# A change to a kernel

A Trainium2 kernel in raw Bass for eight cores. Each change is traced through the code before it is run; then its result is given, and at the end why.

## The inputs

From the reference program:

~~~python
D_MODEL = 2048
BATCH = 4
SEQ = 2048
DEPTH = 1
SSM_WIDTH = D_MODEL // 2
SSM_GROUP = 16
SSM_GROUPS = SSM_WIDTH // SSM_GROUP
SSM_STATE = 64
DT_MIN = 0.001
DT_MAX = 0.1
POOL_WIDTH = D_MODEL // 2
POOL_WINDOWS = (2, 4, 8, 16)
POOL_GROUP = POOL_WIDTH // len(POOL_WINDOWS)
N_BRANCH = 2
IN_WIDTH = SSM_WIDTH + POOL_WIDTH + N_BRANCH * D_MODEL
D_FF = 4 * D_MODEL
N_MOD = 6
LN_EPS = 1e-5
ALPHA = (2.0 * DEPTH) ** 0.25
BETA = (8.0 * DEPTH) ** -0.25
def setup_inputs(seed: int = 0) -> dict:
    key = jax.random.key(seed)
    ks = jax.random.split(key, 26)
    f32 = jnp.float32
    L = DEPTH
    def nrm(k, shape, scale):
        return jax.random.normal(k, shape, f32) * scale
    n_idx = jnp.arange(SSM_STATE, dtype=f32)
    return {
        'x': nrm(ks[0], (BATCH, SEQ, D_MODEL), 1.0),
        'c': nrm(ks[1], (BATCH, D_MODEL), 1.0),
        'w_ada': nrm(ks[2], (L, D_MODEL, N_MOD * D_MODEL), 0.5 * D_MODEL ** -0.5),
        'b_ada': nrm(ks[3], (L, N_MOD * D_MODEL), 0.02),
        'w_in': nrm(ks[4], (L, D_MODEL, IN_WIDTH), D_MODEL ** -0.5),
        'lam_re': -0.5 + nrm(ks[5], (L, SSM_GROUPS, SSM_STATE), 0.01),
        'lam_im': math.pi * n_idx + nrm(ks[6], (L, SSM_GROUPS, SSM_STATE), 0.01),
        'log_dt': jax.random.uniform(ks[7], (L, SSM_GROUPS), f32,
                                     math.log(DT_MIN), math.log(DT_MAX)),
        'ssm_b_re': nrm(ks[8], (L, SSM_GROUPS, SSM_STATE, SSM_GROUP), (2.0 * SSM_GROUP) ** -0.5),
        'ssm_b_im': nrm(ks[9], (L, SSM_GROUPS, SSM_STATE, SSM_GROUP), (2.0 * SSM_GROUP) ** -0.5),
        'ssm_c_re': nrm(ks[10], (L, SSM_GROUPS, SSM_GROUP, SSM_STATE), (2.0 * SSM_STATE) ** -0.5),
        'ssm_c_im': nrm(ks[11], (L, SSM_GROUPS, SSM_GROUP, SSM_STATE), (2.0 * SSM_STATE) ** -0.5),
        'ssm_d': nrm(ks[12], (L, SSM_WIDTH), 1.0),
        'w_glu_val': nrm(ks[13], (L, SSM_WIDTH, D_MODEL), BETA * SSM_WIDTH ** -0.5),
        'w_glu_gate': nrm(ks[14], (L, SSM_WIDTH, D_MODEL), SSM_WIDTH ** -0.5),
        'w_pool': nrm(ks[15], (L, len(POOL_WINDOWS), POOL_GROUP, POOL_GROUP), POOL_GROUP ** -0.5),
        'pool_scale': 1.0 + nrm(ks[16], (L, POOL_WIDTH), 0.1),
        'w_pool_out': nrm(ks[17], (L, POOL_WIDTH, D_MODEL), BETA * POOL_WIDTH ** -0.5),
        'w_out': nrm(ks[18], (L, D_MODEL, D_MODEL), BETA * D_MODEL ** -0.5),
        'ln1_g': 1.0 + nrm(ks[19], (L, D_MODEL), 0.02),
        'ln1_b': nrm(ks[20], (L, D_MODEL), 0.02),
        'w_ff1': nrm(ks[21], (L, D_MODEL, D_FF), D_MODEL ** -0.5),
        'w_ff2': nrm(ks[22], (L, D_FF, D_MODEL), BETA * D_FF ** -0.5),
        'ln2_g': 1.0 + nrm(ks[23], (L, D_MODEL), 0.02),
        'ln2_b': nrm(ks[24], (L, D_MODEL), 0.02),
    }
~~~

## The kernel

This version passes the check below. Parts that the changes do not touch are left out, as marked.

~~~python
import numpy as np
from contextlib import ExitStack
import concourse.bass as bass
import concourse.mybir as mybir
from concourse.bass_utils import run_bass_kernel_spmd
F32 = mybir.dt.float32
BF16 = mybir.dt.bfloat16
I32 = mybir.dt.int32
ALU = mybir.AluOpType
AF = mybir.ActivationFunctionType
AX = mybir.AxisListType
D = 2048
T = 1024
DFF = 8192
KB = 1024
ALPHA = float(2.0 ** 0.25)
EPS = 1e-5
TWO_PI = float(2.0 * np.pi)
SIN_SCALE = TWO_PI * 0.9999995
GELU_C = 1.5957691216057308
HALF_PI = float(np.pi / 2)
# ... lines 22 to 37 left out
def ff2_order(qd):
    return last_ff2_order() if qd == 3 else [(nb, j) for nb in range(4) for j in range(8)]
class Psum:
    def __init__(self):
# ... lines 42 to 49 stand in the diff
def psum_plan():
    p = Psum()
    p.claim("c")
    p.claim("lam")
    for i in range(4):
# ... lines 55 to 65 stand in the diff
                p.claim("trp", j, q)
        if j:
            for n2 in range(2):
# ... lines 69 to 84 left out
        for g2 in range(2):
# ... lines 86 to 174 left out
def build():
# ... lines 176 to 206 left out
    maskT_d = din("maskT", [128, 128])
    kvec_d = din("kvec", [128, 8])
# ... lines 209 to 214 left out
    with es:
        def sb(shape, dtype, name):
            return es.enter_context(nc.sbuf_tensor("s_" + name, list(shape), dtype))
        def sem(name):
            return es.enter_context(nc.semaphore(name))
        bank = [es.enter_context(nc.psum_tensor("bank%d" % i, [128, 512], F32)) for i in range(8)]
        ARENA = sb([128, 196 * 512], BF16, "arena")
        identf = sb([128, 128], F32, "identf")
        identb = sb([128, 128], BF16, "identb")
        flag = sb([128, 1], F32, "flag")
        crep = sb([128, 16, 128], BF16, "crep")
        modA = sb([128, 4, 16], F32, "modA")
        bcol = sb([128, 4, 16], F32, "bcol")
        sc1p = sb([128, 16], F32, "sc1p")
        G2 = sb([128, 16], F32, "G2")
# ... lines 230 to 235 stand in the diff
        xinit = sb([128, 2, 32], F32, "xinit")
        stat = sb([128, 2, 4, 6], F32, "stat")
        mv = sb([128, 8, 2], F32, "mv")
        rstd = sb([128, 8], F32, "rstd")
        nmr = sb([128, 8], F32, "nmr")
        sdv = sb([128, 8], F32, "sdv")
        bada = [sb([128, 512], F32, "bada%d" % i) for i in range(2)]
        bank_full = [sem("bank_full%d" % i) for i in range(8)]
        bank_free = [sem("bank_free%d" % i) for i in range(8)]
        c_ld = sem("c_ld")
        lam_ld = sem("lam_ld")
        bc_ld = [sem("bc_ld%d" % i) for i in range(4)]
        vec_ld = sem("vec_ld")
# ... lines 249 to 255 stand in the diff
        ln2_ld = sem("ln2_ld")
        out_st = sem("out_st")
        dve_step = sem("dve_step")
        small_rdy = sem("small_rdy")
# ... lines 260 to 270 stand in the diff
        std_rdy = sem("std_rdy")
        nbf_rdy = sem("nbf_rdy")
        xnmr_rdy = sem("xnmr_rdy")
# ... lines 274 to 292 left out
        def at_kb(off, n, dt):
            v = ARENA[:, off // 2:(off + n) // 2]
            return v.bitcast(dt) if dt != BF16 else v
        BIG, RB = 64 * KB, 152 * KB
        def carve(base, off, n, dt):
            return at_kb(base + off, n, dt)
        def fb(b):
            return bank[b][:]
        def bb(b):
            return bank[b].bitcast(BF16)[:]
        wb = [at_kb(o * KB, 16 * KB, BF16).rearrange("p (a b) -> p a b", a=16) for o in (0, 16, 168, 32, 128)]
        HTf = at_kb(32 * KB, 32 * KB, BF16)
        HT = HTf.rearrange("p (a b) -> p a b", a=16)
        small_f = lambda off, n: carve(BIG, off, n, F32)
        cT = small_f(0, 64)
        lll = small_f(128, 384)
# ... lines 309 to 315 stand in the diff
        LT = [small_f(16 * KB + 1024 * i, 1024).rearrange("p (g k) -> p g k", g=32) for i in range(8)]
        kang, kdec, msin, mcos, mag, magn, LTs, LTc = LT
        vst = [small_f(32 * KB + 512 * i, 512) for i in range(4)]
        dsm = small_f(34 * KB, 64)
        dst_ = small_f(34 * KB + 64, 512)
        bst = small_f(35 * KB, 512)
        maskT = small_f(36 * KB, 512)
        kvec = small_f(36 * KB + 512, 32)
        iota = small_f(37 * KB, 512)
        bcA = [carve(RB, 8 * KB * i, 8 * KB, F32) for i in range(4)]
        lamA = [carve(RB, 32 * KB + 512 * i, 512, F32) for i in range(3)]
        ld2 = carve(RB, 32 * KB + 1536, 8, F32)
        HT32 = HTf.bitcast(F32)
        T1 = carve(RB, 0, 2 * KB, F32).rearrange("p (g h) -> p g h", g=32)
        T2 = carve(RB, 2 * KB, 2 * KB, F32).rearrange("p (g h) -> p g h", g=32)
# ... lines 331 to 337 stand in the diff
        Cimn = carve(BIG, 80 * KB, 8 * KB, BF16).rearrange("p (g n) -> p g n", g=32)
        TC = carve(RB, 0, 16 * KB, F32).rearrange("p (g c) -> p g c", g=32)
# ... lines 340 to 363 stand in the diff
        upT = carve(BIG, 40 * KB, 33280, F32).rearrange("p (k j c) -> p k j c", k=8, j=8)
        pA = carve(BIG, 73 * KB, 4160, F32).rearrange("p (j c) -> p j c", j=8)
        pB = carve(BIG, 78 * KB, 4160, F32).rearrange("p (j c) -> p j c", j=8)
        rct = carve(BIG, 83 * KB, 4096, F32).rearrange("p (j c) -> p j c", j=8)
        pooledT = carve(RB, 0, 16 * KB, BF16).rearrange("p (k n) -> p k n", k=8)
        qsT = carve(BIG, 16 * KB, 16 * KB, BF16).rearrange("p (k n) -> p k n", k=8)
        merged = at_kb(128 * KB, 32 * KB, BF16).rearrange("p (j m c) -> p j m c", j=8, m=16)
        tmpA = at_kb(96 * KB, 16 * KB, F32).rearrange("p (m n) -> p m n", m=4)
        tmpB = at_kb(112 * KB, 16 * KB, F32).rearrange("p (m n) -> p m n", m=4)
        gate = [at_kb(160 * KB, 2 * KB, F32), at_kb(162 * KB, 2 * KB, F32)]
        mg1 = [at_kb((186 + 2 * i) * KB, 2 * KB, F32) for i in range(4)]
        mg2 = [at_kb(o * KB, 2 * KB, F32) for o in (164, 166, 184, 194)]
        xres = at_kb(64 * KB, 64 * KB, F32).rearrange("p (j d) -> p j d", j=8)
# ... lines 377 to 384 left out
        xpv = x_prev.rearrange("(c j) d -> c j d", j=8)
        xov = x_own.rearrange("(c j) d -> c j d", j=8)
        outv = out_d.rearrange("(c j) d -> c j d", j=8)
        def full(e, *key):
            b, n = at[key]
            e.wait_ge(bank_full[b], n + 1)
            return b
        def evicted(e, *keys):
            most = {}
            for key in keys:
                b, n = at[key]
                most[b] = max(most.get(b, 0), n + 1)
            for b in sorted(most):
                e.wait_ge(bank_free[b], most[b])
# ... lines 399 to 404 left out
        def pe_program(t):
            def claim(*key):
                b, n = at[key]
                if n:
                    t.wait_ge(bank_free[b], n)
                return b
            def group(key, n, lhs, rhs, cols=512):
# ... lines 412 to 414 left out
                i.then_inc(bank_full[b], 1)
# ... lines 416 to 419 left out
            def tr32(b, col0, in_ap, npart):
                return t.transpose(out=fb(b)[:, col0:col0 + npart], in_=in_ap, identity=identf[0:npart, 0:npart])
            def ada_columns(*name):
                w = weights(*name)
                b = claim(*name)
                for m in range(4):
                    for kc in range(16):
                        i = t.matmul(fb(b)[:, m:m + 1], lhsT=w[:, kc, m * 128:(m + 1) * 128], rhs=crep[:, kc, 0:1], start=(kc == 0), stop=(kc == 15))
                i.then_inc(bank_full[b], 1)
            def ada_row(*name):
                w = weights(*name)
                group(name, 16, lambda kc: crep[:, kc, :], lambda kc: w[:, kc, :])
# ... lines 432 to 438 stand in the diff
            t.wait_ge(small_rdy, 1)
            tr32(b, 64, lamA[2][0:32, :], 32).then_inc(bank_full[b], 1)
            for s in range(4):
# ... lines 442 to 449 left out
                i.then_inc(bank_full[b], 1)
            b = claim("vec")
            t.wait_ge(vec_ld, 16 * 6)
            tr32(b, 16, vst[1][0:16, :], 16)
            tr32(b, 32, vst[2][0:16, :], 16)
            tr32(b, 48, vst[3][0:8, :], 8)
            tr32(b, 128, bst[0:64, :], 64)
# ... lines 457 to 490 stand in the diff
                    for kk in range(16 // q):
                        kc = 16 // q * h + kk
                        i = t.transpose(out=bb(b)[:, kk * 128:(kk + 1) * 128], in_=src[:, kc * 128:(kc + 1) * 128], identity=identb[:])
                    i.then_inc(bank_full[b], 1)
            def u_rows(kind, j, h, w):
                for n2 in range(2):
                    group((kind, j, n2), 16, lambda kc: h[:, kc, :], lambda kc: w[n2][:, kc, :])
            def scan_in(kind, b8, U, tm):
                if b8 == 0:
                    evicted(t, *[("up" if kind == "p" else "uo", j, n2) for j in range(8) for n2 in range(2)])
                b = claim("ug" + kind, b8)
                for gi in range(8):
                    i = t.transpose(out=bb(b)[:, gi * 128:(gi + 1) * 128], in_=U[:, 8 * b8 + gi].rearrange("p i h -> p (i h)"), identity=identb[:])
                i.then_inc(bank_full[b], 1)
                evicted(t, ("ug" + kind, b8))
                for ri in range(2):
# ... lines 507 to 511 left out
                    i.then_inc(bank_full[b], 1)
            wu = [weights("wu", 0), weights("wu", 1)]
            for j in range(9):
                if j < 8:
                    t.wait_ge(nbf_rdy, j + 1)
# ... lines 517 to 524 left out
            for j in range(9):
                if j < 8:
                    t.wait_ge(nbf_rdy, 8 + j + 1)
# ... lines 528 to 532 left out
            for b8 in range(8):
                scan_in("o", b8, Uown, to)
                for g2 in range(2):
                    pr = slice(64 * g2, 64 * g2 + 64)
                    b = claim("xc", b8, g2)
                    t.wait_ge(x_rdy, b8 + 1)
                    for gi in range(4):
                        cols = slice(gi * 128, (gi + 1) * 128)
                        t.matmul(fb(b)[:, cols], lhsT=to.xre[pr, gi, :], rhs=Cre[pr, 4 * b8 + gi, :], start=True, stop=False)
                        i = t.matmul(fb(b)[:, cols], lhsT=to.xim[pr, gi, :], rhs=Cimn[pr, 4 * b8 + gi, :], start=False, stop=True)
                    i.then_inc(bank_full[b], 1)
# ... lines 544 to 546 left out
                    i.then_inc(bank_full[b], 1)
# ... lines 548 to 556 left out
                i.then_inc(bank_full[b], 1)
# ... lines 558 to 567 left out
            for gi in range(4):
                t.wait_ge(pooled_rdy, 2 * gi + 2)
# ... lines 570 to 597 left out
            def w_out_group(nb, j):
# ... lines 599 to 604 left out
                i.then_inc(bank_full[b], 1)
# ... lines 606 to 616 left out
            for qd in range(4):
# ... lines 618 to 625 left out
                for n, (nb, j) in enumerate(ff2_order(qd)):
# ... lines 627 to 632 left out
                    i.then_inc(bank_full[b], 1)
        def act_program(s):
            def trig(k, needs, **kw):
                if needs:
                    s.wait_ge(arg_rdy, needs)
                s.activation(**kw).then_inc(trig_rdy, 1)
            def small(out, in_, sem_):
                s.dma_start(out=out, in_=in_, allow_slow_non_contiguous=True).then_inc(sem_, 16)
# ... lines 641 to 647 left out
            small(bst[0:32, :], b_ada[0, 0:2 * D].rearrange("(r p) -> r p", p=128), vec_ld)
            small(bst[32:64, :], b_ada[0, 3 * D:5 * D].rearrange("(r p) -> r p", p=128), vec_ld)
            b = full(s, "c")
            s.activation(out=cact, in_=fb(b)[:, 0:16], func=AF.Silu).then_inc(bank_free[b], 1)
# ... lines 652 to 655 left out
            evicted(s, ("lam",))
            trig(0, 0, out=dt_t, in_=ldt, func=AF.Exp)
            trig(1, 1, out=m8[:], in_=a_t, func=AF.Exp, scale=8.0)
            trig(2, 2, out=magn, in_=kdec, func=AF.Exp, scale=-1.0)
            trig(3, 2, out=mag, in_=kdec, func=AF.Exp)
# ... lines 661 to 683 stand in the diff
                s.activation(out=sdv[:, j:j + 1], in_=mv[:, j, 1:2], func=AF.Sqrt, bias=EPS).then_inc(std_rdy, 1)
            def evict_transposes(kind, j, dst, scale, bias):
                for q in (0, 2):
                    b = full(s, kind, j, q)
                    for kk in range(4):
                        kc = 4 * q + kk
                        i = s.activation(out=dst(kc), in_=bb(b)[:, kk * 128:(kk + 1) * 128], func=AF.Identity, scale=scale[:, kc:kc + 1], bias=bias[:, kc:kc + 1])
                    i.then_inc(bank_free[b], 1)
            def modulated(kind, j, dst):
                b = full(s, kind, j, 0)
                for kc in range(8):
                    i = s.activation(out=dst(kc), in_=bb(b)[:, kc * 128:(kc + 1) * 128], func=AF.Identity, scale=sc1p[:, kc:kc + 1], bias=modA[:, 0, kc:kc + 1])
                i.then_inc(bank_free[b], 1)
            def normal(k, kind):
                j = k % 8
# ... lines 699 to 705 stand in the diff
            def evict_ug(kind, b8, tm):
                b = full(s, "ug" + kind, b8)
                if kind == "p" and b8:
# ... lines 709 to 711 left out
                s.activation(out=tm.ug.rearrange("p g c -> p (g c)"), in_=bb(b), func=AF.Copy).then_inc(bank_free[b], 1)
# ... lines 713 to 747 left out
            for b8 in range(8):
                evict_ug("o", b8, to)
                for g2 in range(2):
# ... lines 751 to 755 left out
                    s.activation(out=tmpC, in_=fb(b), func=AF.Copy).then_inc(bank_free[b], 1)
                    evicted(s, ("xc", b8, g2))
                    s.activation(out=sqb, in_=to.ysb, func=AF.Square).then_inc(sq_rdy, 1)
                    s.wait_ge(garg_rdy, q + 1)
                    s.activation(out=to.sg, in_=sqb, func=AF.Sigmoid, scale=GELU_C).then_inc(gsig_rdy, 1)
                b = full(s, "z", b8)
                s.activation(out=zT[:, b8, :], in_=bb(b), func=AF.Copy).then_inc(bank_free[b], 1)
            stage_end(s, 3, act_end)
            for k8 in range(8):
                for half in range(2):
                    b = full(s, "uq", k8, half)
                    s.activation(out=upT[:, k8, 4 * half:4 * half + 4, 2:130], in_=fb(b).rearrange("p (j c) -> p j c", j=4), func=AF.Copy).then_inc(bank_free[b], 1)
            for k8 in range(8):
                for half in range(2):
                    b = full(s, "pw", k8, half)
                    s.activation(out=qsT[:, k8, half * 512:(half + 1) * 512], in_=fb(b), func=AF.Identity, scale=pscale[:, k8:k8 + 1]).then_inc(bank_free[b], 1)
            def sigmoid(i, *key):
                b = full(s, *key)
                s.activation(out=gate[i % 2], in_=fb(b), func=AF.Sigmoid).then_inc(bank_free[b], 1)
            for mb in range(4):
# ... lines 776 to 789 left out
                for i in range(8):
                    b = full(s, "po", mb, i)
                    s.activation(out=tmpB[:, i // 2, (i % 2) * 512:(i % 2 + 1) * 512], in_=fb(b), func=AF.Copy).then_inc(bank_free[b], 1)
# ... lines 793 to 798 left out
            def normalise(j):
# ... lines 800 to 803 left out
                s.activation(out=nb2[j % 2], in_=xres[:, j, :], func=AF.Identity, scale=rstd[:, j:j + 1], bias=nmr[:, j:j + 1]).then_inc(norm_rdy, 1)
# ... lines 805 to 811 left out
            for qd in range(4):
                for i, (f, half) in enumerate(ff1_order(qd)):
# ... lines 814 to 817 left out
                    s.activation(out=rl[n % 2], in_=fb(b), func=AF.Relu).then_inc(bank_free[b], 1)
# ... lines 819 to 823 left out
            for j in range(8):
                deviation(24 + j)
                s.wait_ge(fshift_rdy, j + 1)
                s.activation(out=xres[:, j, :], in_=xres[:, j, :], func=AF.Identity, scale=rstd[:, j:j + 1], bias=nmr[:, j:j + 1]).then_inc(fact_rdy, 1)
        def dve_program(v):
# ... lines 829 to 834 left out
            def ada_columns_add(row, k, *name):
                b = full(v, *name)
                i = v.tensor_tensor(out=modA[:, row, 4 * k:4 * k + 4], in0=fb(b)[:, 0:4], in1=bcol[:, row, 4 * k:4 * k + 4], op=ALU.add)
                i.then_inc(bank_free[b], 1)
            def ada_row_add(n, dst, *name):
                b = full(v, *name)
                v.wait_ge(bada_ld[n % 2], 16 * (n // 2 + 1))
                v.tensor_tensor(out=dst, in0=fb(b), in1=bada[n % 2][:], op=ALU.add).then_inc(bank_free[b], 1)
            def dv(i):
                step(i)
# ... lines 845 to 851 stand in the diff
                v.tensor_copy(out=HT32[0:32, n * 2048:(n + 1) * 2048].rearrange("q (h g p) -> q h g p", h=16, g=2),
                              in_=bcA[n][0:32, :].rearrange("q (g p h) -> q h g p", g=2, p=64)).then_inc(permb_rdy, 1)
            b = full(v, "lam")
            v.tensor_copy(out=lll, in_=fb(b)[:, 0:96]).then_inc(bank_free[b], 1)
            evicted(v, ("c",))
            v.tensor_copy(out=crep[:], in_=cact.unsqueeze(2).broadcast_to([128, 16, 128])).then_inc(crep_rdy, 1)
            v.wait_ge(vec_ld, 16 * 6)
            v.tensor_copy(out=dst_[0:64, :].rearrange("q (i h) -> q i h", i=8), in_=dsm[0:64, :].unsqueeze(1).broadcast_to([64, 8, 16])).then_inc(small_rdy, 1)
            evicted(v, ("lam",))
            v.wait_ge(trig_rdy, 1)
            to_act(v.tensor_tensor(out=a_t, in0=lr, in1=dt_t, op=ALU.mult))
# ... lines 863 to 869 stand in the diff
            dv(v.tensor_tensor(out=kang, in0=b8(thn), in1=kv, op=ALU.mult))
            def less_whole(out, x, tmp, off):
                dv(v.tensor_scalar(out=tmp, in0=x, scalar1=off, scalar2=ROUND, op0=ALU.add, op1=ALU.add))
                to_act(v.scalar_tensor_tensor(out=out, in0=tmp, scalar=ROUND, in1=x, op0=ALU.subtract, op1=ALU.subtract))
            less_whole(msin, kang, msin, 0.0)
            less_whole(mcos, kang, mcos, 0.25)
            for n, dst in enumerate((bre, bim, Cq_re, Cq_im)):
                b = full(v, "perm", n)
                v.tensor_copy(out=dst, in_=fb(b).rearrange("p (h g) -> p g h", h=16)).then_inc(bank_free[b], 1)
            step(v.tensor_copy(out=identb[:], in_=identf[:]))
            evicted(v, *[("perm", n) for n in range(4)])
            dv(v.tensor_scalar(out=th8n[:], in0=thn, scalar1=8.0, scalar2=None, op0=ALU.mult))
            step(v.tensor_tensor(out=tA, in0=lr, in1=lr, op=ALU.mult))
            step(v.tensor_tensor(out=tB, in0=li, in1=li, op=ALU.mult))
            settled()
            dv(v.tensor_tensor(out=den, in0=tA, in1=tB, op=ALU.add))
            dv(v.reciprocal(out=rden, in_=den))
            v.wait_ge(trig_rdy, 6)
# ... lines 888 to 909 left out
            bk16 = lambda a: a.unsqueeze(3).broadcast_to([128, 32, 8, 16])
            bj8 = lambda a: a.unsqueeze(2).broadcast_to([128, 32, 8, 16])
# ... lines 912 to 915 left out
                settled()
                return v.tensor_tensor(out=v4(out), in0=P1, in1=P2, op=op)
            dv(half_product(Rm[0], bb_re, pre, bb_im, pim, ALU.subtract))
# ... lines 919 to 934 stand in the diff
            v.tensor_tensor(out=modA[:, 0:2, :], in0=modA[:, 0:2, :], in1=bcol[:, 0:2, :], op=ALU.add).then_inc(bank_free[b], 1)
            evicted(v, ("ada",), ("vec",))
            v.tensor_scalar(out=sc1p[:], in0=modA[:, 1, :], scalar1=1.0, scalar2=None, op0=ALU.add).then_inc(mod_rdy, 1)
            for g4 in range(16):
                b = full(v, "toep", g4)
                tg = Tsb.rearrange("p (q two) n -> p q two n", two=2)[:, (g4 // 2) * 4:(g4 // 2) * 4 + 4, g4 % 2, :]
                v.tensor_tensor(out=tg, in0=fb(b).rearrange("p (a b) -> p a b", a=4), in1=maskT.unsqueeze(1).broadcast_to([128, 4, 128]), op=ALU.mult).then_inc(bank_free[b], 1)
            def stats(k, rows):
                j = k % 8
                for q in range(4):
                    i = v.bn_stats(out=stat[:, 0, q, :], in_=rows[:, q * 512:(q + 1) * 512])
                step(i)
                deviation(k, 0)
            def deviation(k, half):
                j = k % 8
                settled()
                v.bn_aggr(out=mv[:, j, :], in_=stat[:, half].rearrange("p a b -> p (a b)")).then_inc(var_rdy, 1)
                v.wait_ge(std_rdy, k + 1)
                step(v.reciprocal(out=rstd[:, j:j + 1], in_=sdv[:, j:j + 1]))
# ... lines 954 to 962 stand in the diff
            def tile_factors(k):
                j = k % 8
                v.wait_ge(std_rdy, k + 1)
                step(v.reciprocal(out=rstd[:, j:j + 1], in_=sdv[:, j:j + 1]))
                settled()
                v.tensor_scalar(out=nmr[:, j:j + 1], in0=mv[:, j, 0:1], scalar1=rstd[:, j:j + 1], scalar2=-1.0, op0=ALU.mult, op1=ALU.mult).then_inc(xnmr_rdy, 1)
            def modulated(kind, j, dst):
                b = full(v, kind, j, 1)
                for kk in range(8):
                    i = v.tensor_scalar(out=dst(8 + kk), in0=bb(b)[:, kk * 128:(kk + 1) * 128], scalar1=sc1p[:, 8 + kk:9 + kk], scalar2=modA[:, 0, 8 + kk:9 + kk], op0=ALU.mult, op1=ALU.add)
                i.then_inc(bank_free[b], 1)
            def evict_transposes(kind, j, dst, scale, bias):
                for q in (1, 3):
                    b = full(v, kind, j, q)
                    for kk in range(4):
                        kc = 4 * q + kk
                        i = v.tensor_scalar(out=dst(kc), in0=bb(b)[:, kk * 128:(kk + 1) * 128], scalar1=scale[:, kc:kc + 1], scalar2=bias[:, kc:kc + 1], op0=ALU.mult, op1=ALU.add)
                    i.then_inc(bank_free[b], 1)
            def evict_u(kind, j, U):
                b = full(v, kind, j, 1)
                v.tensor_copy(out=U[:, 32:64, j, :], in_=fb(b).rearrange("p (g h) -> p g h", g=32)).then_inc(bank_free[b], 1)
            def scan(kind, b8, tm):
# ... lines 985 to 997 left out
                v.tensor_tensor(out=tm.t1, in0=s_im, in1=tcd, op=ALU.mult).then_inc(bank_free[b_im], 1)
                v.tensor_tensor(out=tm.t2, in0=s_re, in1=tsd, op=ALU.mult).then_inc(bank_free[b_re], 1)
# ... lines 1000 to 1016 left out
                if kind == "p":
# ... lines 1018 to 1027 left out
                    step(v.tensor_tensor(out=xinit[:, 1, gqs], in0=s1, in1=s2, op=ALU.add))
                    settled()
                    return
                tcr, tsr = TC[:, gqs, :], TS[:, gqs, :]
# ... lines 1032 to 1036 left out
                    full(v, "xc", b8 - 1, 1)
                step(v.tensor_tensor(out=tm.xre, in0=tm.t1, in1=tm.t2, op=ALU.subtract))
                settled()
                step(v.tensor_tensor(out=tm.t1, in0=tcr, in1=wi, op=ALU.mult))
# ... lines 1041 to 1046 stand in the diff
            v.wait_ge(mod_rdy, 1)
            for j in range(8):
                if j + 2 < 8:
                    tile_stats(j + 2)
                if j >= 2:
                    full(v, "up", j - 2, 1)
                    v.wait_ge(tail_rdy, j - 1)
# ... lines 1054 to 1059 stand in the diff
            for b8 in range(8):
                scan("p", b8, tp)
            stage_end(v, 1, dve_end)
            for k in (8, 9):
                tile_stats(k)
                tile_factors(k)
            for j in range(8):
                if j + 2 < 8:
                    tile_stats(8 + j + 2)
                modulated("tro", j, lambda kc: HT[:, kc, j * 128:(j + 1) * 128])
# ... lines 1070 to 1075 left out
            for b8 in range(8):
                scan("o", b8, to)
                for g2 in range(2):
# ... lines 1079 to 1081 left out
                    v.tensor_tensor(out=to.ysb, in0=fb(b), in1=tmpC, op=ALU.add).then_inc(bank_free[b], 1)
# ... lines 1083 to 1085 left out
                    v.tensor_tensor(out=sqb, in0=sqb, in1=to.ysb, op=ALU.mult).then_inc(garg_rdy, 1)
# ... lines 1087 to 1089 left out
                    v.tensor_tensor(out=to.zt[:, :, :, g2, :].rearrange("p j q h -> p q j h"), in0=to.sg.rearrange("p (q j h) -> p q j h", q=4, j=8),
                                    in1=to.ysb.rearrange("p (q j h) -> p q j h", q=4, j=8), op=ALU.mult).then_inc(z_rdy, 1)
# ... lines 1092 to 1100 left out
            for k8 in range(8):
                b = full(v, "ut", k8)
                v.tensor_scalar(out=upT[:, k8, :, 0:2], in0=fb(b)[:, 0:16].rearrange("p (j c) -> p j c", j=8), scalar1=flag[:, 0:1], scalar2=None, op0=ALU.mult).then_inc(bank_free[b], 1)
            for gi in range(4):
                for a in range(2):
# ... lines 1106 to 1121 left out
                    v.wait_ge(rct_ld, 16 * (gi + 1))
# ... lines 1123 to 1126 left out
            for mb in range(4):
                cell = lambda tile, i: tile[:, i // 2, (i % 2) * 512:(i % 2 + 1) * 512]
                for i in range(8):
                    b = full(v, "val", mb, i)
                    evicted(v, ("gate", mb, i))
                    v.tensor_tensor(out=cell(tmpA, i), in0=fb(b), in1=gate[i % 2], op=ALU.mult).then_inc(bank_free[b], 1)
# ... lines 1133 to 1136 left out
                for i in range(8):
# ... lines 1138 to 1141 left out
                    v.tensor_tensor(out=merged[:, half, 4 * mb + i // 2, :], in0=gate[i % 2].rearrange("p (j c) -> p j c", j=4),
                                    in1=cell(tmpA, i).rearrange("p (j c) -> p j c", j=4), op=ALU.add).then_inc(merged_rdy, 1)
# ... lines 1144 to 1151 left out
            v.tensor_tensor(out=G2[:], in0=G2[:], in1=lnA[:, 0, :], op=ALU.mult).then_inc(g2b2_rdy, 1)
            v.wait_ge(g2b2_rdy, 1)
            def residual_add(n, nb, j):
# ... lines 1155 to 1158 left out
                v.tensor_tensor(out=tq[n % 4], in0=fb(b), in1=mg1[nb], op=ALU.mult).then_inc(bank_free[b], 1)
                evicted(v, ("wo", nb, j))
                step(v.scalar_tensor_tensor(out=xres[:, j, ns], in0=xres[:, j, ns], scalar=ALPHA, in1=tq[n % 4], op0=ALU.mult, op1=ALU.add))
            def norm_part(j):
                settled()
                stats(16 + j, xres[:, j, :])
                v.tensor_scalar(out=nmr[:, j:j + 1], in0=mv[:, j, 0:1], scalar1=rstd[:, j:j + 1], scalar2=-1.0, op0=ALU.mult, op1=ALU.mult).then_inc(lnmr_rdy, 1)
# ... lines 1166 to 1178 left out
            def second_residual(j):
# ... lines 1180 to 1185 left out
                v.scalar_tensor_tensor(out=xres[:, j, :], in0=ln1[1], scalar=ALPHA, in1=xres[:, j, :], op0=ALU.mult, op1=ALU.add).then_inc(res_rdy, 1)
            def mlp_add(n, qd, nb, j):
                ns = slice(nb * 512, (nb + 1) * 512)
                b = full(v, "f2", qd, nb, j)
                v.tensor_tensor(out=tf[n % 4], in0=fb(b), in1=mg2[nb], op=ALU.mult).then_inc(bank_free[b], 1)
# ... lines 1191 to 1216 left out
            def last_norm(j):
                deviation(24 + j, j % 2)
                v.tensor_scalar(out=nmr[:, j:j + 1], in0=mv[:, j, 0:1], scalar1=rstd[:, j:j + 1], scalar2=-1.0, op0=ALU.mult, op1=ALU.mult).then_inc(fshift_rdy, 1)
            def last_scale(j):
# ... lines 1221 to 1224 left out
                v.tensor_tensor(out=xres[:, j, :], in0=xres[:, j, :], in1=ln2[1], op=ALU.add).then_inc(fout_rdy, 1)
# ... lines 1226 to 1280 left out
        def sp_program(y):
            def small(out, in_, sem_):
                y.dma_start(out=out, in_=in_, allow_slow_non_contiguous=True).then_inc(sem_, 16)
            small(identf[:], identf_d, c_ld)
# ... lines 1285 to 1293 stand in the diff
            def bias(n, name, n0):
                if n >= 2:
# ... lines 1296 to 1304 stand in the diff
            stage_end(y, 3, None)
            for gi in range(4):
                if gi:
                    y.wait_ge(pooled_rdy, 2 * gi)
                y.dma_start(out=rct, in_=rc_d[gi:gi + 1, :].rearrange("o (j c) -> o j c", j=8).broadcast_to([128, 8, 128])).then_inc(rct_ld, 16)
            for k in range(4):
                bias(4 + k, ("g2", k), 5 * D + k * 512)
            for j in range(8):
# ... lines 1313 to 1318 left out
                y.dma_start(out=xres[:, j, :], in_=xov[:, j, :]).then_inc(xres_ld[j], 16)
            full(y, "wo", 1, 7)
            y.dma_start(out=ln1[0], in_=ln1_g.broadcast_to([128, D])).then_inc(ln1_ld, 16)
            y.dma_start(out=ln1[1], in_=ln1_b.broadcast_to([128, D])).then_inc(ln1_ld, 16)
# ... lines 1323 to 1325 left out
            y.dma_start(out=ln2[0], in_=ln2_g.broadcast_to([128, D])).then_inc(ln2_ld, 16)
            y.dma_start(out=ln2[1], in_=ln2_b.broadcast_to([128, D])).then_inc(ln2_ld, 16)
# ... lines 1328 to 1348 left out
def _consts(half):
    identf = np.eye(128, dtype=np.float32)
    ih = np.arange(128) // 16
    maskT = (ih[None, :] >= ih[:, None]).astype(np.float32)
    kvec = np.tile(np.arange(7, -1, -1, dtype=np.float32)[None, :], (128, 1))
# ... lines 1354 to 1357 left out
    return dict(identf=identf, maskT=maskT, kvec=kvec, iota=iota, rc=rc)
# ... lines 1359 to 1395 left out
~~~

## The check

Each version is built for the chip and then run in the instruction-level simulator with its race detector on. The run must end, and the outputs must be finite and agree with the reference within bounds. A version can fail by a data race, a semaphore race, a deadlock, NaN or inf, wrong values, a read of memory that it has not written, or a refusal by the build. The simulator fills memory that was never written with NaN and refuses most reads of bytes that still belong to an earlier tile.

## Change 1, to the kernel above

~~~diff
--- before.py
+++ after.py
@@ -42,8 +42,11 @@
         self.at = {}
         self.uses = [0] * 8
         self.turn = 0
+        self.skip = None
     def claim(self, *key):
         b = self.turn
+        if b == self.skip:
+            b = (b + 1) % 8
         self.turn = (b + 1) % 8
         self.at[key] = (b, self.uses[b])
         self.uses[b] += 1
@@ -55,11 +58,13 @@
         p.claim("perm", i)
     p.claim("vec")
     p.claim("ada")
+    p.skip = 7
     for r in range(2):
         for g8 in range(4):
             p.claim("minT", r, g8)
     for g4 in range(16):
         p.claim("toep", g4)
+    p.skip = None
     for j in range(9):
         if j < 8:
             for q in range(2):
@@ -230,6 +235,7 @@
         B2 = sb([128, 16], F32, "B2")
         lnA = sb([128, 2, 16], F32, "lnA")
         pscale = sb([128, 8], F32, "pscale")
+        dvec = sb([128, 64], F32, "dvec")
         th8n = sb([128, 32], F32, "th8n")
         m8 = sb([128, 32], F32, "m8")
         tail = sb([128, 16, 16], BF16, "tail")
@@ -249,7 +255,7 @@
         tab_ld = sem("tab_ld")
         w_ld = [sem("w_ld%d" % i) for i in range(5)]
         bada_ld = [sem("bada_ld0"), sem("bada_ld1")]
-        xt_ld = [sem("xt_ld0"), sem("xt_ld1")]
+        xt_ld = [sem("xt_ld%d" % i) for i in range(3)]
         rct_ld = sem("rct_ld")
         xres_ld = [sem("xres_ld%d" % j) for j in range(8)]
         ln1_ld = sem("ln1_ld")
@@ -260,11 +266,11 @@
         permb_rdy = sem("permb_rdy")
         permc_rdy = sem("permc_rdy")
         ada_read = sem("ada_read")
-        diag_rdy = sem("diag_rdy")
         crep_rdy = sem("crep_rdy")
         arg_rdy = sem("arg_rdy")
         trig_rdy = sem("trig_rdy")
         mats_rdy = sem("mats_rdy")
+        skip_rdy = sem("skip_rdy")
         mod_rdy = sem("mod_rdy")
         res_rdy = sem("res_rdy")
         var_rdy = sem("var_rdy")
@@ -309,7 +315,6 @@
         lr, li, ldt = [small_f(128 * i, 128) for i in (1, 2, 3)]
         g16 = lambda off: small_f(off, 2 * KB).rearrange("p (g h) -> p g h", g=32)
         bre, bim, Cq_re, Cq_im = [g16((1 + 2 * i) * KB) for i in range(4)]
-        dvec = small_f(35 * KB + 512, 256)
         cact = small_f(9 * KB + 256, 64)
         dt_t, a_t, th_t, abm1, abim, den, rden, fre, fim, tA, tB, thn = [small_f(10 * KB + 128 * i, 128) for i in range(12)]
         bb_re, bb_im = g16(12 * KB), g16(14 * KB)
@@ -331,7 +336,6 @@
         P1 = carve(RB, 0, 16 * KB, F32).rearrange("p (g k h) -> p g k h", g=32, k=8)
         P2 = carve(RB, 16 * KB, 16 * KB, F32).rearrange("p (g k h) -> p g k h", g=32, k=8)
         Rm = [HTf[:, 4096 * i:4096 * (i + 1)].rearrange("p (g n) -> p g n", g=32) for i in range(2)]
-        Dg = [small_f((16 + 2 * i) * KB, 2 * KB).rearrange("p (a b) -> p a b", a=4) for i in range(4)]
         MinT = carve(BIG, 40 * KB, 16 * KB, BF16).rearrange("p (g r m) -> p g r m", g=32, r=2)
         Tsb = carve(BIG, 56 * KB, 16 * KB, BF16).rearrange("p (g n) -> p g n", g=64)
         Cre = carve(BIG, 72 * KB, 8 * KB, BF16).rearrange("p (g n) -> p g n", g=32)
@@ -340,24 +344,24 @@
         TS = carve(RB, 16 * KB, 16 * KB, F32).rearrange("p (g c) -> p g c", g=32)
         turns = HTf[:, 8192:16384].bitcast(F32).rearrange("p (g c) -> p g c", g=32)
         whole = carve(BIG, 0, 16 * KB, F32).rearrange("p (g c) -> p g c", g=32)
-        xt = [at_kb(186 * KB, 8 * KB, F32), carve(BIG, 24 * KB, 8 * KB, F32)]
+        xt = [at_kb(186 * KB, 8 * KB, F32), carve(BIG, 24 * KB, 8 * KB, F32), carve(BIG, 16 * KB, 8 * KB, F32)]
         nbf = [carve(BIG, 32 * KB, 4 * KB, BF16), carve(BIG, 36 * KB, 4 * KB, BF16)]
-        Uprev = HTf[:, 0:8192].rearrange("p (g i h) -> p g i h", g=64, i=8)
+        Uprev = carve(BIG, 0, 16 * KB, BF16).rearrange("p (g i h) -> p g i h", g=64, i=8)
         hpT = [HTf[:, 8192 + 2048 * i:10240 + 2048 * i].rearrange("p (a b) -> p a b", a=16) for i in range(2)]
         Uown = carve(BIG, 0, 16 * KB, BF16).rearrange("p (g i h) -> p g i h", g=64, i=8)
         class ScanTiles:
-            def __init__(self, base):
-                self.ug = carve(BIG, base, 2048, BF16).rearrange("p (g c) -> p g c", g=8)
-                f4 = lambda o, n: carve(BIG, base + o, n, F32).rearrange("p (g c) -> p g c", g=4)
+            def __init__(self, region, base):
+                self.ug = carve(region, base, 2048, BF16).rearrange("p (g c) -> p g c", g=8)
+                f4 = lambda o, n: carve(region, base + o, n, F32).rearrange("p (g c) -> p g c", g=4)
                 self.vre, self.vim, self.t1, self.t2 = [f4(2048 * i, 2048) for i in range(1, 5)]
                 self.wre, self.wim = f4(10240, 2064), f4(12352, 2064)
-                self.xre = carve(BIG, base + 14464, 1024, BF16).rearrange("p (g c) -> p g c", g=4)
-                self.xim = carve(BIG, base + 15488, 1024, BF16).rearrange("p (g c) -> p g c", g=4)
-                self.ysb = carve(BIG, base + 16512, 2048, F32)
-                self.sg = carve(BIG, base + 18560, 2048, F32)
-                self.zt = carve(BIG, base + 20608, 2048, BF16).rearrange("p (j q g2 h) -> p j q g2 h", j=8, q=4, g2=2)
-        tp = ScanTiles(0)
-        to = ScanTiles(16 * KB)
+                self.xre = carve(region, base + 14464, 1024, BF16).rearrange("p (g c) -> p g c", g=4)
+                self.xim = carve(region, base + 15488, 1024, BF16).rearrange("p (g c) -> p g c", g=4)
+                self.ysb = carve(region, base + 16512, 2048, F32)
+                self.sg = carve(region, base + 18560, 2048, F32)
+                self.zt = carve(region, base + 20608, 2048, BF16).rearrange("p (j q g2 h) -> p j q g2 h", j=8, q=4, g2=2)
+        tp = ScanTiles(32 * KB, 0)
+        to = ScanTiles(BIG, 16 * KB)
         zT = carve(BIG, 0, 16 * KB, BF16).rearrange("p (b n) -> p b n", b=8)
         tmpC = to.t1.rearrange("p g c -> p (g c)")
         sqb = to.t2.rearrange("p g c -> p (g c)")
@@ -432,7 +436,7 @@
             t.wait_ge(c_ld, 16 * 2)
             b = claim("c")
             tr32(b, 0, vst[0][0:16, :], 16).then_inc(bank_full[b], 1)
-            t.wait_ge(lam_ld, 16 * 3)
+            t.wait_ge(lam_ld, 16 * 4)
             b = claim("lam")
             tr32(b, 0, lamA[0][0:32, :], 32)
             tr32(b, 32, lamA[1][0:32, :], 32)
@@ -457,34 +461,39 @@
             t.wait_ge(small_rdy, 2)
             tr32(b, 64, dst_[0:64, :], 64).then_inc(bank_full[b], 1)
             t.wait_ge(crep_rdy, 1)
-            b = claim("ada")
+            ab = claim("ada")
+            def matrices_in():
+                t.wait_ge(mats_rdy, 1)
+                for r in range(2):
+                    for g8 in range(4):
+                        b = claim("minT", r, g8)
+                        for gi in range(8):
+                            i = t.transpose(out=bb(b)[:, gi * 128:(gi + 1) * 128], in_=Rm[r][:, g8 * 8 + gi, :], identity=identb[:])
+                        i.then_inc(bank_full[b], 1)
+            def toeplitz(g4):
+                pr = slice(64 * (g4 % 2), 64 * (g4 % 2) + 64)
+                b = claim("toep", g4)
+                for gi in range(4):
+                    gq = (g4 // 2) * 4 + gi
+                    cols = slice(gi * 128, (gi + 1) * 128)
+                    t.matmul(fb(b)[:, cols], lhsT=Rm[0][pr, gq, :], rhs=Cre[pr, gq, :], start=True, stop=False)
+                    i = t.matmul(fb(b)[:, cols], lhsT=Rm[1][pr, gq, :], rhs=Cimn[pr, gq, :], start=False, stop=True)
+                i.then_inc(bank_full[b], 1)
             for n in range(8):
                 w = weights("ada", n).rearrange("p a b -> p (a b)").rearrange("p (k n) -> p k n", k=4)
                 for m in range(16):
                     for kc in range(4):
-                        i = t.matmul(fb(b)[:, 16 * n + m:16 * n + m + 1], lhsT=w[:, kc, m * 128:(m + 1) * 128],
+                        i = t.matmul(fb(ab)[:, 16 * n + m:16 * n + m + 1], lhsT=w[:, kc, m * 128:(m + 1) * 128],
                                      rhs=crep[:, 4 * (n % 4) + kc, 0:1], start=(kc == 0), stop=(kc == 3))
                 if n < 7:
                     i.then_inc(ada_read, 1)
-            i.then_inc(bank_full[b], 1)
-            t.wait_ge(mats_rdy, 1)
-            for r in range(2):
-                for g8 in range(4):
-                    b = claim("minT", r, g8)
-                    for gi in range(8):
-                        i = t.transpose(out=bb(b)[:, gi * 128:(gi + 1) * 128], in_=Rm[r][:, g8 * 8 + gi, :], identity=identb[:])
-                    i.then_inc(bank_full[b], 1)
-            for g4 in range(16):
-                pr = slice(64 * (g4 % 2), 64 * (g4 % 2) + 64)
-                b = claim("toep", g4)
-                t.wait_ge(diag_rdy, g4 + 1)
-                for gi in range(4):
-                    gq = (g4 // 2) * 4 + gi
-                    cols = slice(gi * 128, (gi + 1) * 128)
-                    t.matmul(fb(b)[:, cols], lhsT=Rm[0][pr, gq, :], rhs=Cre[pr, gq, :], start=True, stop=False)
-                    t.matmul(fb(b)[:, cols], lhsT=Rm[1][pr, gq, :], rhs=Cimn[pr, gq, :], start=False, stop=False)
-                    i = t.matmul(fb(b)[:, cols], lhsT=identf[:], rhs=Dg[g4 % 4][:, gi, :], start=False, stop=True)
-                i.then_inc(bank_full[b], 1)
+                else:
+                    i.then_inc(bank_full[ab], 1)
+                if n == 5:
+                    matrices_in()
+                if n >= 6:
+                    for g4 in range(8):
+                        toeplitz(8 * (n - 6) + g4)
             def transposes(kind, j, src, q):
                 for h in range(q):
                     b = claim(kind, j, h)
@@ -661,23 +670,11 @@
             trig(4, 3, out=LTs, in_=msin, func=AF.Sin, scale=-SIN_SCALE)
             trig(5, 4, out=LTc, in_=mcos, func=AF.Sin, scale=-SIN_SCALE, bias=HALF_PI)
             trig(6, 5, out=TS, in_=whole, func=AF.Sin, scale=-SIN_SCALE)
-            trig(7, 6, out=TC, in_=whole, func=AF.Sin, scale=-SIN_SCALE, bias=HALF_PI)
-            def diagonals(g4):
-                for gi in range(4):
-                    g = 2 * ((g4 // 2) * 4 + gi) + g4 % 2
-                    i = s.activation(out=Dg[g4 % 4][:, gi, :], in_=identf[:], func=AF.Identity, scale=dvec[:, g:g + 1])
-                i.then_inc(diag_rdy, 1)
-            s.wait_ge(mats_rdy, 1)
-            evicted(s, ("vec",))
-            for g4 in range(4):
-                diagonals(g4)
+            trig(7, 6, out=TC, in_=TC, func=AF.Sin, scale=-SIN_SCALE, bias=HALF_PI)
             for r in range(2):
                 for g8 in range(4):
                     b = full(s, "minT", r, g8)
                     s.activation(out=MinT[:, g8 * 8:(g8 + 1) * 8, r, :], in_=bb(b).rearrange("p (g m) -> p g m", g=8), func=AF.Copy).then_inc(bank_free[b], 1)
-            for g4 in range(4, 16):
-                full(s, "toep", g4 - 4)
-                diagonals(g4)
             def deviation(k):
                 j = k % 8
                 s.wait_ge(var_rdy, k + 1)
@@ -699,7 +696,7 @@
                 s.wait_ge(xnmr_rdy, k + 1)
                 if j >= 2:
                     full(s, kind, j - 2, 1)
-                s.activation(out=nbf[j % 2], in_=xt[j % 2], func=AF.Identity, scale=rstd[:, j:j + 1], bias=nmr[:, j:j + 1]).then_inc(nbf_rdy, 1)
+                s.activation(out=nbf[j % 2], in_=xt[k % 3], func=AF.Identity, scale=rstd[:, j:j + 1], bias=nmr[:, j:j + 1]).then_inc(nbf_rdy, 1)
             def evict_u(kind, j, U):
                 b = full(s, kind, j, 0)
                 s.activation(out=U[:, 0:32, j, :], in_=fb(b).rearrange("p (g h) -> p g h", g=32), func=AF.Copy).then_inc(bank_free[b], 1)
@@ -845,7 +842,7 @@
                 settled()
             def to_act(i):
                 i.then_inc(arg_rdy, 1)
-            v.wait_ge(lam_ld, 16 * 3)
+            v.wait_ge(lam_ld, 16 * 4)
             v.tensor_copy(out=lamA[2][0:32, :].rearrange("q (a p) -> q a p", a=2), in_=ld2[0:32, :].unsqueeze(2).broadcast_to([32, 2, 64])).then_inc(small_rdy, 1)
             for n in (0, 1):
                 v.wait_ge(bc_ld[n], 16)
@@ -863,7 +860,6 @@
             dv(v.tensor_tensor(out=th_t, in0=li, in1=dt_t, op=ALU.mult))
             v.wait_ge(arg_rdy, 1)
             dv(v.tensor_scalar(out=thn, in0=th_t, scalar1=1.0 / TWO_PI, scalar2=None, op0=ALU.mult))
-            v.wait_ge(tab_ld, 16 * 4)
             kv = kvec.unsqueeze(1).broadcast_to([128, 32, 8])
             b8 = lambda a: a.unsqueeze(2).broadcast_to([128, 32, 8])
             to_act(v.tensor_tensor(out=kdec, in0=b8(a_t), in1=kv, op=ALU.mult))
@@ -919,16 +915,16 @@
             dv(half_product(Rm[1], bb_re, pim, bb_im, pre, ALU.add))
             dv(half_product(Cre, Cq_re, nre, Cq_im, nim, ALU.add))
             half_product(Cimn, Cq_re, nim, Cq_im, nre, ALU.subtract).then_inc(mats_rdy, 1)
+            v.wait_ge(tab_ld, 16 * 3)
             dv(v.tensor_tensor(out=turns, in0=th8n[:].unsqueeze(2).broadcast_to([128, 32, 128]), in1=iota.unsqueeze(1).broadcast_to([128, 32, 128]), op=ALU.mult))
             v.wait_ge(mats_rdy, 1)
             less_whole(whole, turns, whole, 0.0)
-            v.wait_ge(trig_rdy, 7)
-            less_whole(whole, turns, whole, 0.25)
+            less_whole(TC, turns, TC, 0.25)
             b = full(v, "vec")
             v.tensor_copy(out=lnA[:].rearrange("p a b -> p (a b)"), in_=fb(b)[:, 16:48])
             v.tensor_copy(out=pscale[:], in_=fb(b)[:, 48:56])
             v.tensor_copy(out=bcol[:].rearrange("p a b -> p (a b)"), in_=fb(b)[:, 128:192])
-            v.tensor_copy(out=dvec, in_=fb(b)[:, 64:128]).then_inc(bank_free[b], 1)
+            v.tensor_copy(out=dvec[:], in_=fb(b)[:, 64:128]).then_inc(bank_free[b], 1)
             b = full(v, "ada")
             step(v.tensor_reduce(out=modA[:, 0:2, :], in_=fb(b)[:, 0:128].rearrange("p (r q m) -> p r m q", r=2, q=4), axis=AX.X, op=ALU.add))
             settled()
@@ -954,9 +950,9 @@
                 settled()
             def tile_stats(k):
                 j = k % 8
-                v.wait_ge(xt_ld[j % 2], 16 * (k // 2 + 1))
+                v.wait_ge(xt_ld[k % 3], 16 * (k // 3 + 1))
                 for q in range(4):
-                    i = v.bn_stats(out=stat[:, 0, q, :], in_=xt[j % 2][:, q * 512:(q + 1) * 512])
+                    i = v.bn_stats(out=stat[:, 0, q, :], in_=xt[k % 3][:, q * 512:(q + 1) * 512])
                 step(i)
                 settled()
                 v.bn_aggr(out=mv[:, j, :], in_=stat[:, 0].rearrange("p a b -> p (a b)")).then_inc(var_rdy, 1)
@@ -1041,6 +1037,9 @@
                 step(v.tensor_tensor(out=tm.t2, in0=tsr, in1=wr, op=ALU.mult))
                 settled()
                 v.tensor_tensor(out=tm.xim, in0=tm.t1, in1=tm.t2, op=ALU.add).then_inc(x_rdy, 1)
+            def skip(j):
+                for g in range(8 * j, 8 * j + 8):
+                    v.scalar_tensor_tensor(out=Tsb[:, g, :], in0=identb[:], scalar=dvec[:, g:g + 1], in1=Tsb[:, g, :], op0=ALU.mult, op1=ALU.add).then_inc(skip_rdy, 1)
             for k in (0, 1):
                 tile_stats(k)
                 tile_factors(k)
@@ -1054,6 +1053,9 @@
                 modulated("trp", j, lambda kc: hpT[j % 2][:, kc, :])
                 if j + 2 < 8:
                     tile_factors(j + 2)
+                if j == 0:
+                    evicted(v, *[("toep", g4) for g4 in range(16)])
+                skip(j)
                 if j:
                     evict_u("up", j - 1, Uprev)
             evict_u("up", 7, Uprev)
@@ -1285,9 +1287,9 @@
             small(lamA[0][0:32, :], lam_re.rearrange("(gq g2) p -> gq (g2 p)", g2=2), lam_ld)
             small(lamA[1][0:32, :], lam_im.rearrange("(gq g2) p -> gq (g2 p)", g2=2), lam_ld)
             small(ld2[0:32, :], log_dt.rearrange("(gq g2) -> gq g2", g2=2), lam_ld)
+            small(kvec, kvec_d, lam_ld)
             small(bcA[0][0:32, :], sb_re.rearrange("(gq g2) p h -> gq (g2 p h)", g2=2), bc_ld[0])
             small(bcA[1][0:32, :], sb_im.rearrange("(gq g2) p h -> gq (g2 p h)", g2=2), bc_ld[1])
-            small(kvec, kvec_d, tab_ld)
             small(iota, iota_d, tab_ld)
             small(maskT, maskT_d, tab_ld)
             small(flag[:], flag_d, tab_ld)
@@ -1296,9 +1298,11 @@
                     evicted(y, (("g1", "g2")[(n - 2) // 4], (n - 2) % 4))
                 y.dma_start(out=bada[n % 2][:], in_=b_ada[:, n0:n0 + 512].broadcast_to([128, 512])).then_inc(bada_ld[n % 2], 16)
             for k in range(16):
-                if k >= 2:
-                    y.wait_ge(nbf_rdy, k - 1)
-                y.dma_start(out=xt[k % 2], in_=(xpv if k < 8 else xov)[:, k % 8, :]).then_inc(xt_ld[k % 2], 16)
+                if k == 2:
+                    y.wait_ge(mats_rdy, 1)
+                if k >= 3:
+                    y.wait_ge(nbf_rdy, k - 2)
+                y.dma_start(out=xt[k % 3], in_=(xpv if k < 8 else xov)[:, k % 8, :]).then_inc(xt_ld[k % 3], 16)
             for k in range(4):
                 bias(k, ("g1", k), 2 * D + k * 512)
             stage_end(y, 2, None)
~~~

### Trace

1. Hunks, in order.
   - `Psum` gets `skip`; bank 7 is skipped for the `minT` and `toep` claims.
   - `dvec` becomes its own SBUF tensor [128, 64].
   - `xt_ld` grows to three semaphores; `diag_rdy` goes and `skip_rdy` comes.
   - The old `dvec` and `Dg` carves go.
   - `xt` gains a third slot at BIG+16 KiB; `Uprev` moves to BIG+0; `tp` moves to arena 32 KiB.
   - TensorE: the `lam_ld` count becomes 64. `minT` runs after ada trip 5, `toep` 0-7 after trip 6, `toep` 8-15 after trip 7. The diagonal matmul goes.
   - ScalarE: trig 7 runs in place on `TC`; the diagonals go; `normal` reads `xt[k % 3]`.
   - VectorE: the `lam_ld` and `tab_ld` counts change, the turn reduction into `TC` no longer waits for trig 7, and `skip(j)` updates `Tsb`.
   - SP: `kvec` counts on `lam_ld`; the `xt` loop uses three slots.

2. The bank plan by hand. Claims are `c`=0, `lam`=1, `perm` 0-3 = 2-5, `vec`=6, `ada`=7, after which `turn` is 0. With `skip = 7` the eight `minT` claims take 0, 1, 2, 3, 4, 5, 6 and then, since `b == self.skip` gives `(7 + 1) % 8`, bank 0 again. `turn` is then 1. The `toep` claims follow: 0→1, 1→2, 2→3, 3→4, 4→5, 5→6, 6→0, 7→1, 8→2. The skip does keep bank 7 from being claimed while `ada` is open.

3. Use counts on bank 1: `lam` is use 0, `minT(0,1)` use 1, `toep` 0 use 2, `toep` 7 use 3. `claim` does `if n: t.wait_ge(bank_free[b], n)`, so `toep` 7 waits for `bank_free[1] >= 3`. The increments are one from the copy to `lll` (`lam`), one from ScalarE's `MinT` copy, and the third from evicting `toep` 0. ScalarE no longer touches `toep`; only VectorE's `tensor_tensor(out=tg, ... maskT ...)` frees it.

4. Does the TensorE order leave that eviction reachable? After `n == 5` come the `minT` transposes; ScalarE can evict all eight, since its preceding trig steps need only `arg_rdy` up to 6, supplied by VectorE before it waits for `ada`. Trip n=6 runs its 64 ada matmuls, increments `ada_read`, and then runs `for g4 in range(8): toeplitz(8 * (n - 6) + g4)`. `toep` 0-5 take banks 1-6 and `toep` 6 takes bank 0, all freed by the `minT` copies and earlier evictions. `toep` 7 waits for `toep` 0 to be evicted.

5. Where is VectorE at that moment? Its printed order is: both `less_whole` calls, `full(v, "vec")`, the copies, then `b = full(v, "ada")`, the reduction, the `modA` add, `sc1p`, and only then `for g4 in range(16)` with `full(v, "toep", g4)`. `full(v, "ada")` waits for `bank_full[7] >= 1`. `ada` is the first user of bank 7, so no earlier increment exists. The only increment is `i.then_inc(bank_full[ab], 1)` in the else branch, at n=7.

6. Joining both: n=7 on TensorE's program follows `toep` 7. `toep` 7 waits for `toep` 0's eviction; that follows VectorE's wait for `ada`; `ada` becomes full only at n=7. The cycle is closed, with no timing in it. Previously all of `ada` was issued before any `toep`, so the wait order agreed. Seven banks hold `toep` 0-6, but the loop issues eight before trip 7.

7. Could unseen lines break the cycle? Lines between the `vec` copies and the `toep` loop on VectorE are printed, and so is the whole TensorE loop over n. `weights` is left out, but it can only add waits ahead of trip 7. An extra increment of `bank_free[1]` would have to come from another user of that bank, and all its earlier users (`lam`, `minT(0,1)`) appear with one increment each. The plan and the programs share `at`.

8. Remaining places. `kvec` is now covered: `lam_ld` 64 is awaited on VectorE before `kdec`, and TensorE waits for the full 64, so no intermediate count decides anything. `iota`, `maskT` and `flag` are three loads, matching `tab_ld` 48, awaited before `iota` is read.

9. `TC` overlaps `P1` (RB+0, 16 KiB). The last `half_product` reads `P1` and increments `mats_rdy`; `v.wait_ge(mats_rdy, 1)` stands before the write to `TC`. Trig 7 waits for `arg_rdy` 6, which the second `to_act` of this pair gives. That closes.

10. `xt[2]` at BIG+16..24 KiB lies over `LT`. SP waits for `mats_rdy` at k=2, after VectorE's products; the lines forming some operands are left out. Per-slot counts: k=0, 3, 6 on slot 0 give 16, 32, 48, matching `16 * (k // 3 + 1)`. Reuse at k waits for `nbf_rdy >= k - 2`, the normalisation of tile k-3. That holds.

11. `Uprev` over `whole` (BIG+0..16 KiB): ScalarE's trig 6 reads `whole` ahead of its `std_rdy` increments, which VectorE awaits before any `evict_u`. `tp` covers 32 KiB onwards; its fields used for kind "p" end by base+16512, and `hpT` begins at base+16384, where `xim` ends at 16512. Whether the p scan writes `xim` is settled by `if kind == "p": ... return`, before `xre` and `xim`. No clash.

12. `skip(j)` reads `identb`, `dvec` and `Tsb`, all in SBUF, starting at partition 0. `evicted(v, toep...)` at j=0 orders its read of `Tsb` after the masked copies. No printed changed line waits on `skip_rdy`, but later `x_rdy` and `z` traffic comes from VectorE afterwards. It is never reached here anyway.

13. Weighing: one fault is certain on every schedule, the three-way cycle of `toep` 7's bank 1, the eviction of `toep` 0, and the `ada` bank. Nothing found earlier races or reads unwritten bytes. The forecast is that TensorE stops at the claim for `toep` 7 and VectorE stops at `full(v, "ada")`, and the run does not end.

Verdict before the run: it deadlocks (chance of passing: 3 in 100).

### Result

The version deadlocked.

~~~text
DeadlockException: Deadlock detected!
simulate(): machine quiescent with 5 timeline(s) still parked — deadlock:
  Core 0: PE waits for ACT, ACT waits for DVE, DVE waits for PE.
  Core 0: PE is stuck at I-720 (EventSemaphore, just before kernel.py:479): bank_free1 (Sem109) is 2 and must be >= 3. ACT I-11142 (Activation, kernel.py:692) would add 1, but comes 56 instructions after I-11086, where ACT is stuck; 88 more instructions would add to it.
  Core 0: ACT is stuck at I-11086 (EventSemaphore, just before kernel.py:681): var_rdy (Sem158) is 0 and must be >= 1. DVE I-12683 (BNStatsAggregate, kernel.py:958) would add 1, but comes 45 instructions after I-12638, where DVE is stuck; 31 more instructions would add to it.
  Core 0: DVE is stuck at I-12638 (EventSemaphore, just before kernel.py:929): bank_full7 (Sem107) is 0 and must be >= 1. PE I-793 (Matmult, kernel.py:486) would add 1, but comes 73 instructions after I-720, where PE is stuck; 86 more instructions would add to it.
  Core 0: PL is stuck at I-15653 (EventSemaphore, just before kernel.py:1244): bank_full7 (Sem107) is 0 and must be >= 1. PE I-793 (Matmult, kernel.py:486) would add 1, but comes 73 instructions after I-720, where PE is stuck; 86 more instructions would add to it.
  Core 0: SP is stuck at I-15818 (EventSemaphore, just before kernel.py:1305): nbf_rdy (Sem160) is 0 and must be >= 1. ACT I-11089 (Activation, kernel.py:699) would add 1, but comes 3 instructions after I-11086, where ACT is stuck; 15 more instructions would add to it.
~~~

## Trying a fix

Steps 4 to 6 of the trace found this cycle. PE's `bank_free1` 2 of 3 is the claim of `toep` 7 waiting for `toep` 0; DVE's `bank_full7` 0 of 1 is its wait for `ada`. ACT, PL and SP only follow. Seven usable banks allow seven `toep` groups before trip 7.

~~~diff
--- before.py
+++ after.py
@@ -493,6 +493,6 @@
                     matrices_in()
                 if n >= 6:
-                    for g4 in range(8):
-                        toeplitz(8 * (n - 6) + g4)
+                    for g4 in (range(7) if n == 6 else range(7, 16)):
+                        toeplitz(g4)
             def transposes(kind, j, src, q):
                 for h in range(q):
~~~

After trip 6 only `toep` 0 to 6 are issued, on banks 1 to 6 and 0, all freed by the `minT` copies. Trip 7 then fills bank 7, VectorE passes `ada` and evicts `toep` 0, and `toep` 7 can claim bank 1. Claim order and use counts stay. The risk is a fault hidden behind the deadlock: the moved `Uprev` and `tp`, the third `xt` slot, or a left-out reader of `Tsb`. The printed orders for these appear to hold. Chance of passing: 85 in 100.

The patched version passed the check.

The run confirms that nothing else in this version trips the check; it was not run on a chip. The patch cures the fault: claims, banks and waits stay, and only the split of the `toep` groups around trip 7 moves, from 8 and 8 to 7 and 9. It gives up issuing `toep` 7 before trip 7. The moved tiles and left-out readers of `Tsb` passed in this run, but the forecast's word on the latter rested on unseen lines.

## Why change 1 failed

A group may be issued ahead of the matmul that fills a bank only if its claim does not need an eviction that comes after the wait for that bank. In the passing kernel every `ada` matmul preceded the first `toep` claim. The rule comes from the code's wait order. A chip would hang too (not run): the Trainium skill on debugging hangs lists unsatisfiable semaphore waits as a cause.

The trace in hindsight. Steps 4 to 6 decided it and hold. The `xt_ld`, `tab_ld` and `arg_rdy` counts recompute as stated. Step 1 misnames one wait: the removed `v.wait_ge(trig_rdy, 7)` waited for seven increments, so for `trig(6, ...)`, the old reader of `whole`, and not for `trig(7, ...)`; the new code needs no such wait because the second reduction writes `TC` and leaves `whole` alone. The 16512 in step 11 is a loose bound: it is the end of `xim`, which kind "p" does not reach before its `return`; the field before `xre` and `xim`, `wim`, ends at 14416, below `hpT` at 16384, so the conclusion stands.

The diff itself settles that nothing waits on `skip_rdy`, since it creates that semaphore and adds no wait on it. How the later reads of `Tsb` are ordered after `skip(j)` rests on left-out lines, as does part of step 10. The first run stopped before any `skip(j)`. It did reach the third slot: SP, stuck at `nbf_rdy` >= 1, was at k=3 and had already issued the load into `xt[2]`. The patched version ran through both and passed. The stop of TensorE at the `toep` 7 claim and of VectorE at `ada`, forecast in step 13, is confirmed.

To carry over. When groups are moved ahead of the last matmuls that fill a bank, count the groups issued before that part against the free banks, and check whether the engine that evicts them waits for that same bank first.
